# A change to a kernel

A Trainium2 kernel in raw Bass. Each change is traced through the code before it is run; then its result is given, and at the end why.

## The inputs

From the reference program:

~~~python
D_MODEL = 1024
BATCH = 1
SEQ = 512
DEPTH = 1
CHUNK = 64
Q_BLOCK = 128
EPS = 1e-6
POOL_WIDTH = D_MODEL // 4
POOL_WINDOWS = (2, 4, 8, 16)
POOL_GROUPS = len(POOL_WINDOWS)
POOL_GROUP = POOL_WIDTH // POOL_GROUPS
GLA_WIDTH = D_MODEL // 4
GLA_HEADS = 4
GLA_HEAD_DIM = GLA_WIDTH // GLA_HEADS
GLA_GATE_RANK = 16
GLA_TAU = 16.0
FOX_WIDTH = D_MODEL - POOL_WIDTH - GLA_WIDTH
FOX_HEAD_DIM = 64
FOX_HEADS = FOX_WIDTH // FOX_HEAD_DIM
D_FF = ((-(-8 * D_MODEL // 3)) + 255) // 256 * 256
IN_SIZES = (POOL_WIDTH,
            GLA_WIDTH, GLA_WIDTH, GLA_WIDTH, GLA_WIDTH,
            GLA_GATE_RANK,
            FOX_WIDTH, FOX_WIDTH, FOX_WIDTH,
            FOX_HEADS)
IN_WIDTH = sum(IN_SIZES)
MLA_HEADS = 8
MLA_NOPE = 64
MLA_ROPE = 32
MLA_V = 64
MLA_Q_RANK = 384
MLA_KV_RANK = 256
ROPE_BASE = 10000.0
MLA_WIDTH = MLA_HEADS * MLA_V
DSA_HEADS = 8
DSA_HEAD_DIM = 64
DSA_WIDTH = DSA_HEADS * DSA_HEAD_DIM
IDX_HEADS = 8
IDX_DIM = 32
TOPK_MAX = 256
REL_BUCKETS = 32
def setup_inputs(seed=0):
    out = dict(first_inputs(seed))
    for name, value in second_inputs(seed + 1).items():
        if name != "x":
            out[name + "_2"] = value
    return out
def setup_inputs(seed=0):
    import zlib
    import numpy as np
    out = dict(_drawn_inputs(seed))
    spreads = {}
    factors = {'ln1': 3.177,
     'b_a': 3.667,
     'gla_gn': 7.651,
     'ln2': 3.874,
     'norm_g_2': 4.293,
     'g_q_lat_2': 8.0,
     'g_kv_lat_2': 8.0}
    for name, (base, spread) in spreads.items():
        noise = np.random.default_rng([zlib.crc32(name.encode()), seed]).standard_normal(out[name].shape)
        drawn = base * np.exp(spread * noise) if base else spread * noise
        out[name] = __import__('jax').numpy.asarray(drawn.astype(out[name].dtype))
    for name, factor in factors.items():
        out[name] = (out[name] * factor).astype(out[name].dtype)
    return out
~~~

## The kernel

This version passes the check below. Parts that the changes do not touch are left out, as marked.

~~~python
from contextlib import ExitStack
import numpy as np
import concourse.bass as bass
from concourse import mybir
from concourse.alu_op_type import AluOpType as ALU
F32 = mybir.dt.float32
F32R = mybir.dt.float32r
BF16 = mybir.dt.bfloat16
ACT = mybir.ActivationFunctionType
AX = mybir.AxisListType.X
D = 1024
T = 512
# ... lines 13 to 20 left out
REL = 640
# ... lines 22 to 34 left out
def flat(tokens):
    out = []
    for t in tokens:
        if t is None:
            continue
        if isinstance(t, list):
            out += flat(t)
        else:
            out.append(t)
    return out
class Line:
    def __init__(self, sem, alone=False):
        self.sem, self.n, self.todo, self.seen, self.alone = sem, 0, [], {}, alone
    def waits(self, after):
        need = []
        for sem, value in flat(after):
            if self.seen.get(id(sem), 0) < value:
                self.seen[id(sem)] = value
                need.append((sem, value))
        return need
    def __call__(self, make, *after, tell=True):
        if self.alone and self.n:
            after = (*after, (self.sem, self.n))
        self.todo.append((self.waits(after), make, (self.sem, 1) if tell else None))
        if tell:
# ... lines 60 to 62 left out
    def dma(self, landing, make, *after):
        self.todo.append((self.waits(after), make, (landing.sem, 16)))
        landing.n += 16
        return (landing.sem, landing.n)
    def emit(self, eng):
        for need, make, tell in self.todo:
# ... lines 69 to 71 left out
            if tell:
                ins.then_inc(*tell)
# ... lines 74 to 78 left out
        self.ring, self.i, self.buf, self.free = ring, i, ring.bufs[i], free
    def release(self, *tokens):
        self.ring.free[self.i] = flat(tokens)
class Ring:
    def __init__(self, bufs, free=()):
        self.bufs, self.free, self.n = bufs, [list(free) for _ in bufs], 0
    def take(self):
        i = self.n % len(self.bufs)
        self.n += 1
        free = self.free[i]
        assert free is not None, "a buffer is taken before it was released"
        self.free[i] = None
        return Slot(self, i, free)
# ... lines 92 to 95 left out
def weave(main, side, per):
    due = 0.0
    live = True
    rates = per if isinstance(per, list) else [per]
# ... lines 100 to 109 left out
def build(nc, wall, xT, vecs, wa, wp, relb, cf, cph, coh, cb, scratch, outT):
    plan = []
    ctx = ExitStack()
    with ctx:
# ... lines 114 to 116 left out
        def at(name, shape, dt, off):
            return nc.alloc_sbuf_tensor_at(name, shape, dt, offset=off)
# ... lines 119 to 152 left out
        wa_sb = nc.alloc_sbuf_tensor_at("wa_sb", [16, 256], F32, offset=Rf_at)
        wp_sb = nc.alloc_sbuf_tensor_at("wp_sb", [128, 2, 128], F32, offset=Rf_at + KB)
        gmask = nc.alloc_sbuf_tensor_at("gmask", [128, 128], F32, offset=acc1_at)
        gones = nc.alloc_sbuf_tensor_at("gones", [128, 128], F32, offset=acc1_at + 512)
        R = place["at"]
        assert R + 92 * KB <= 229368, R + 92 * KB - 229368
        def sub(name, shape, dt, off):
            return at(name, shape, dt, R + int(off * KB))
# ... lines 161 to 180 left out
        g_S = sub("g_S", [128, 8, 128], F32, 76)
        g_at = sub("g_at", [128, 2, 4, 128], F32, 80)
        icnt = sub("icnt", [128, 2, T], F32, 84)
        rset = sub("rset", [128, T], F32, 88)
        p_u = sub("p_u", [128, 2, 16 + T], F32, 48)
        p_a = [sub(f"p_a{i}", [128, 2, 16 + T], F32, 52.25 + 4.25 * i) for i in range(2)]
        smz = sub("smz", [128, T], F32, 90)
        GH = sub("GH", [128, FH, T], F32R, 0)
        GL = sub("GL", [128, FH, T], F32R, 22)
        fg = [sub(f"fg{i}", [128, T], F32, 44 + 2 * i) for i in range(3)]
        fs = [sub(f"fs{i}", [128, T], F32, 50 + 2 * i) for i in range(3)]
        fa = [sub(f"fa{i}", [128, T], F32, 56 + 2 * i) for i in range(3)]
        i_q = sub("i_q", [128, 2, T], F32, 0)
        i_s = sub("i_s", [128, T], F32, 4)
# ... lines 195 to 201 stand in the diff
        LKL = sub("LKL", [128, 2, T], F32R, 32)
        b_qk = [sub(f"b_qk{i}", [128, 2, T], F32, 16 + 4 * i) for i in range(2)]
        b_v = sub("b_v", [128, 4, T], F32, 24)
        b_t = [sub(f"b_t{i}", [128, T], F32, 32 + 2 * i) for i in range(2)]
        YAH = sub("YAH", [128, 4, T], F32R, 36)
        YAL = sub("YAL", [128, 4, T], F32R, 44)
        a_q = [sub(f"a_q{i}", [128, T], F32, 52 + 4 * i) for i in range(4)]
        a_k = [sub(f"a_k{i}", [128, T], F32, 54 + 4 * i) for i in range(4)]
        a_v = sub("a_v", [128, 4, T], F32, 68)
        YBH = sub("YBH", [128, 4, T], F32R, 52)
        YBL = sub("YBL", [128, 4, T], F32R, 60)
        zb = [sub(f"zb{i}", [128, T], F32, 76 + 2 * i) for i in range(2)]
        Pc = [sub(f"Pc{i}", [128, T], F32, 80 + 2 * i) for i in range(2)]
        PTc = [sub(f"PTc{i}", [128, T], F32, 84 + 2 * i) for i in range(2)]
        RQ = sub("RQ", [128, T], F32, 88)
        RK = sub("RK", [128, T], F32, 90)
        oh = sub("oh", [32, REL], F32, 36)
        brow = sub("brow", [8, REL], F32, 39)
        MGH = sub("MGH", [128, 8, T], F32R, 0)
        MGL = sub("MGL", [128, 8, T], F32R, 16)
        bank = [ctx.enter_context(nc.psum_tensor(f"bank{i}", [128, 512], F32)) for i in range(8)]
        s_pe, s_act, s_dve, s_pool, s_sp = (sem(n) for n in ("pe", "act", "dve", "pool", "sp"))
        PE, AC, DV, PO, SP = Line(s_pe), Line(s_act), Line(s_dve), Line(s_pool, alone=True), Line(s_sp)
        stage_in = [Landing(sem(f"w_in{i}")) for i in range(NST)]
        nland = [0]
        def landing():
            nland[0] += 1
            return Landing(sem(f"land{nland[0]}"))
        dense_ring = Ring(bank[0:2])
        s_ring = Ring(bank[2:4])
        t_ring = Ring(bank[4:6])
        y_ring = Ring(bank[6:8])
        sq_ring = Ring(sqb)
        tmp_ring = Ring(tmpb)
        def mm(out, l, r, start, stop, *after, tell=False):
            return PE(lambda e: nc.tensor.matmul(out, l, r, start=start, stop=stop), *after, tell=tell)
        def act(out, in_, f, *after, bias=None, scale=None, acc=None):
            kw = {}
            if bias is not None:
                kw["bias"] = bias
            if scale is not None:
                kw["scale"] = scale
            if acc is not None:
                kw["accum_out"] = acc
            return AC(lambda e: nc.scalar.activation(out, in_, f, **kw), *after)
# ... lines 247 to 259 left out
        wst = {"ready": {}, "free": [None] * NW, "conv": 0, "dma": 0, "stage_free": [None] * NST,
               "landed": {}, "low": DV}
        def load_unit():
            u = wst["dma"]
            if u >= NU:
                return
            wst["dma"] += 1
            k = u % NST
            wst["landed"][u] = SP.dma(stage_in[k], lambda e: e.dma_start(WS[:, k, :], wall[u]),
                                      wst["stage_free"][k])
        def split_unit():
# ... lines 271 to 275 left out
            a = act(WH[:, j, :], WS[:, k, :], ACT.Copy, wst["landed"][u], wst["free"][j])
# ... lines 277 to 289 left out
        def next_tile(what):
            t = tile_no[0]
            tile_no[0] += 1
            plan.append(what)
# ... lines 294 to 304 left out
        def dense(mat, k0, column, rhs, done, steps=2, ring=None, later=None):
            slot = (ring or dense_ring).take()
            n = len(rhs)
            for k in range(n):
# ... lines 309 to 316 left out
                mm(slot.buf[:, :], wh, rh, first, False, slot.free if first else None, ready, tok)
                mm(slot.buf[:, :], wh, rl, False, False)
                tok2 = mm(slot.buf[:, :], wl, rh, False, last, tell=end)
# ... lines 320 to 327 left out
            else:
                later.append(lambda: slot.release(done(slot.buf, tok2)))
            yield
        def dense_tok(mat, ks, column, lhs, done):
# ... lines 332 to 335 left out
            for k in ks:
                a = next_tile((mat, k, column[:128]))
                b = next_tile((mat, k, column[128:]))
                starts.append(a[3])
                j, c = (a[3] // UT) % NW, (a[3] % UT) * 128
                tiles.append((WH[:, j, c:c + 256], WL[:, j, c:c + 256], a[2]))
            for tb in range(4):
                slot = dense_ring.take()
                cs = slice(tb * 128, tb * 128 + 128)
                for k, (wh, wl, ready) in enumerate(tiles):
                    hh, hl, tok = lhs[k]
                    first, last = k == 0, k == len(tiles) - 1
                    mm(slot.buf[:, 0:256], hh[:, cs], wh, first, False, slot.free if first else None,
                       ready, tok)
                    mm(slot.buf[:, 0:256], hh[:, cs], wl, False, False)
                    tok2 = mm(slot.buf[:, 0:256], hl[:, cs], wh, False, last, tell=last)
# ... lines 352 to 361 left out
        def split_act(hi, lo, src, g, *after, extra=None):
            if g is None:
                a = act(hi, src, ACT.Copy, *after)
                d = tt(DV, lo, src, f32(hi), ALU.subtract, a, *after)
            else:
                a = act(hi, src, ACT.Copy, *after, scale=g)
                d = stt(DV, lo, src, g, f32(hi), ALU.mult, ALU.subtract, a, *after)
            return d
        class Sum:
            def __init__(self, buf, free):
                self.buf, self.tok, self.free = buf, None, free
            def add(self, src, scale, *after, line=None):
                line = line or PO
                s = sq_ring.take()
                a = act(s.buf[:, :], src, ACT.Square, *after, s.free, scale=scale)
# ... lines 377 to 382 left out
        def total(sum_):
            slot = t_ring.take()
            tok = mm(slot.buf[:, :], ones[:, :], sum_.buf[:, :], True, True, sum_.tok, slot.free,
                     c_ones, tell=True)
            return slot, tok
        def total_tok(sums):
            slot = t_ring.take()
            for i, s in enumerate(sums):
                for tb in range(4):
                    last = i == len(sums) - 1 and tb == 3
                    tok = mm(slot.buf[:, 4 * i + tb:4 * i + tb + 1], s.buf[:, tb * 128:tb * 128 + 128],
                             ones[:, 0:1], True, True, s.tok, slot.free, c_ones, tell=last)
            return slot, tok
        def rsqrt(dst, src, n, *after):
            a = act(dst, src, ACT.Ln, *after, scale=1.0 / n, bias=eps[:, :])
# ... lines 398 to 400 left out
        vtok = SP.dma(landing(), lambda e: e.dma_start(V[:, :], vecs))
        x_in = []
        for c in range(NK):
            x_in.append(SP.dma(landing(), lambda e, c=c: e.dma_start(X[:, c, :], xT[:, c, :])))
            if c in (0, 2, 4):
                load_unit()
        lc = landing()
        SP.dma(lc, lambda e: e.dma_start(ident[:, :], cf[:, 0:128]))
        SP.dma(lc, lambda e: e.dma_start(RT[:, :], cf[:, 128:640]))
        SP.dma(lc, lambda e: e.dma_start(identb[:, :, :], cb))
        SP.dma(lc, lambda e: e.dma_start(gmask[:, :], cf[:, 640:768]))
        SP.dma(lc, lambda e: e.dma_start(gones[:, :], cf[:, 768:896]))
        SP.dma(lc, lambda e: e.dma_start(wa_sb[:, :], wa))
        SP.dma(lc, lambda e: e.dma_start(wp_sb[:, :, :], wp))
        SP.dma(lc, lambda e: e.dma_start(icnt[:, :, :], cph[:, 0:1024].rearrange("p (a n) -> p a n", a=2)))
        consts = SP.dma(lc, lambda e: e.dma_start(rset[:, :], cph[:, 1024:1536]))
        act(small[:, 0:1], eps[:, :], ACT.Copy, c_eps)
        sx = Sum(acc[0], None)
        h = []
        for c in range(NK):
            d = split_act(HH[:, c, :], HL[:, c, :], X[:, c, :], vec("ln1", c), x_in[c], vtok)
            h.append((HH[:, c, :], HL[:, c, :], d))
# ... lines 423 to 438 left out
        def out_scaled(dst, k):
            def done(b, tok):
                d = stt(DV, dst, b[:, :], float(k), Rb[:, :], ALU.mult, ALU.mult, tok, stat["b"])
                out_tok.append(d)
# ... lines 443 to 447 left out
        early = Ring([bank[0], bank[1], bank[6], bank[7]])
# ... lines 449 to 452 left out
        for k in range(NK):
            rh, rl, tok = h[k]
            for slot, (column, _) in zip(slots, firsts):
                wh, wl, ready, t = next_tile(("w_in", k, column))
                mm(slot.buf[:, :], wh, rh, k == 0, False, ready, tok)
                mm(slot.buf[:, :], wh, rl, False, False)
                slot.tok = mm(slot.buf[:, :], wl, rh, False, k == NK - 1, tell=True)
# ... lines 460 to 463 left out
        for slot, (_, dst) in zip(slots, firsts):
            slot.release(out_scaled(dst, 1.0)(slot.buf, slot.tok))
        dense_ring.free = early.free[0:2]
        y_ring.free = early.free[2:4]
# ... lines 468 to 486 left out
        lF = landing()
        tokF = dF
        for j in range(3):
# ... lines 490 to 494 left out
            for src, dst, row, mk in ((part, f_lq, 3 + j, m1), (neg, f_lk, j, m2)):
                for hh in range(2):
                    f_aug = SP.dma(lF, lambda e, src=src, dst=dst, row=row, hh=hh: e.dma_start(
                        dst[row:row + 97:32, hh, :], src[32 + 4 * hh:36 + 4 * hh, :]), dp, dn, mk)
        q2.release(tokF, dF)
        def gla_front(hp):
            gb = (g_bc0, g_b2)[hp]
            t1, t2 = tmp_ring.take(), sq_ring.take()
            slot = t_ring.take()
            tok = mm(slot.buf[:, :], wa_sb[0:16, hp * 128:hp * 128 + 128], smz[0:16, :], True, True,
                     sm_tok, consts, slot.free, tell=True)
            d1 = act(t1.buf[:, :], slot.buf[:, :], ACT.Abs, tok, t1.free, vtok, bias=vec("b_a", hp))
            d2 = ts(DV, t2.buf[:, :], slot.buf[:, :], vec("b_a", hp), 0.0, ALU.add, ALU.min, d1, t2.free)
            slot.release(d2)
            a = act(t1.buf[:, :], t1.buf[:, :], ACT.Exp, d1, scale=-1.0)
            a = act(t1.buf[:, :], t1.buf[:, :], ACT.Ln, a, bias=1.0)
            d = tt(DV, t2.buf[:, :], t2.buf[:, :], t1.buf[:, :], ALU.subtract, d2, a)
            t1.release(d)
# ... lines 513 to 515 left out
        def gla_pair(hp):
# ... lines 517 to 546 left out
            for tb in range(4):
                tok = PE(lambda e, tb=tb, b=slot.buf: nc.tensor.transpose(
                    b[:, tb * 128:tb * 128 + 128], g_kh[:, tb * 128:tb * 128 + 128], ident[:, :]),
                    dkh, slot.free, consts, tell=tb == 3)
            akt = act(g_kt[:, :, :].rearrange("p a n -> p (a n)"), slot.buf[:, :], ACT.Copy, tok)
# ... lines 552 to 554 left out
            for hl in range(2):
                slot = s_ring.take()
                for n in range(8):
                    r = slice(64 * hl, 64 * hl + 64)
                    o = slice(64 * (n % 2), 64 * (n % 2) + 64)
                    tok = mm(slot.buf[o, 64 * (n // 2):64 * (n // 2) + 64], g_ki[r, 64 * n:64 * n + 64],
                             g_qi[r, 64 * n:64 * n + 64], True, True, dk, dq, slot.free, tell=n == 7)
                slot.tok = tok
                for par in range(2):
                    o = slice(64 * par, 64 * par + 64)
                    src = slot.buf[o, 0:256].rearrange("p (n c) -> p n c", c=64)
                    dst = g_at[o, hl, :, 64 * par:64 * par + 64]
                    hi = gmask[o, 0:64].unsqueeze(1).broadcast_to([64, 4, 64])
                    lo = gmask[o, 64:128].unsqueeze(1).broadcast_to([64, 4, 64])
                    x1 = tt(DV, dst, src, hi, ALU.min, slot.tok, consts, g_zero)
                    datt.append(tt(DV, dst, dst, lo, ALU.max, x1))
# ... lines 571 to 573 left out
            for par in range(2):
                slot = s_ring.take()
                kv.append(slot)
                r = slice(64 * par, 64 * par + 64)
                for n4 in range(4):
                    tok = mm(slot.buf[:, n4 * 128:n4 * 128 + 128], g_kt[r, n4, :],
                             g_v[r, n4, hp * 128:hp * 128 + 128], True, True, akt, tok_gv, slot.free,
                             tell=n4 == 3)
# ... lines 582 to 584 left out
            for n in range(7):
                slot = kv[n % 2]
                nd = []
                for hl in range(2):
                    r = slice(64 * hl, 64 * hl + 64)
                    src = slot.buf[r, (n // 2) * 128 + 64 * hl:(n // 2) * 128 + 64 * hl + 64]
                    nd.append(stt(DV, g_S[r, n + 1, 64 * hl:64 * hl + 64], g_S[r, n, 64 * hl:64 * hl + 64],
                                  g_e[r, 64 * n + 63:64 * n + 64], src, ALU.mult, ALU.add, slot.tok, dS,
# ... lines 593 to 599 left out
            for n4 in range(4):
                cs = slice(n4 * 128, n4 * 128 + 128)
                for hl in range(2):
                    mm(slot.buf[64 * hl:64 * hl + 64, cs], g_v[:, n4, (2 * hp + hl) * 64:(2 * hp + hl) * 64 + 64],
                       g_at[:, hl, n4, :], True, False, datt, slot.free, tok_gv)
                for par in range(2):
                    n = 2 * n4 + par
                    tok = mm(slot.buf[:, 64 * n:64 * n + 64], g_S[:, n, :], g_qe[:, 64 * n:64 * n + 64],
                             False, par == 1, dS, dqe, tell=True)
# ... lines 609 to 614 left out
            tok = mm(ts_.buf[:, :], gones[:, :], sq.buf[:, :], True, True, a, ts_.free, g_ones, tell=True)
# ... lines 616 to 624 left out
        def gla_out():
            for hp in range(2):
                o = g_q[:, hp, :]
                d = tt(DV, o, o, g_g[:, hp, :], ALU.mult, g_last[hp], tok_gg[hp])
                e = split_act(MH[:, 2 + hp, :], ML[:, 2 + hp, :], o, None, d, f_aug)
# ... lines 630 to 644 left out
        def gla_products():
# ... lines 646 to 650 left out
            def v_out(b, tb, tok):
                a = act(g_v[:, tb, :], b[:, 0:256], ACT.Copy, tok, stat["t"], scale=rtok[:, tb:tb + 1])
                tok_gv.append(a)
# ... lines 654 to 659 left out
        def pool_means():
            z = [PO(lambda e, b=b: e.memset(b[:, :, 0:16], 0.0)) for b in (p_u, *p_a)]
            src, w = p_u, 1
            t = [pu_tok, z]
            C = slice(16, 16 + T)
            for step in range(4):
                dst = p_a[step % 2]
                t = tt(PO, dst[:, :, C], src[:, :, C], src[:, :, 16 - w:16 - w + T], ALU.add, t, p_tok)
# ... lines 668 to 672 left out
                src = dst
                p_tok.append(x2)
        def pool_out():
            for j in range(2):
                slot = t_ring.take()
                tok = mm(slot.buf[:, :], wp_sb[:, j, :], p_d[:, j, :], True, True, p_tok, slot.free, consts,
                         tell=True)
                t1 = tmp_ring.take()
                a = act(t1.buf[:, :], slot.buf[:, :], ACT.Copy, tok, t1.free, scale=vec("pool_scale", j))
                slot.release(a)
                e = split_act(MH[:, j, :], ML[:, j, :], t1.buf[:, :], None, a, f_aug)
                t1.release(e)
# ... lines 685 to 688 left out
        p_ring = Ring(Pb)
        pt_ring = Ring(PTb)
        st_ring = Ring([small[:, 4 * i:4 * i + 4] for i in range(8)])
        def attention(pairs, p_ring, pt_ring, yt_ring):
            to_b, to_c, to_d = [], [], []
            def step_b():
                u = to_b.pop(0)
                slot, pt = t_ring.take(), pt_ring.take()
                for kb in range(u["i"] + 1):
                    tok = PE(lambda e, kb=kb, b=slot.buf, p=u["p"]: nc.tensor.transpose(
                        b[:, kb * 128:kb * 128 + 128], p.buf[:, kb * 128:kb * 128 + 128], ident[:, :]),
                        u["exp"], slot.free, consts, tell=kb == u["i"])
                u["p"].release(tok)
                n = 128 * (u["i"] + 1)
                a = act(pt.buf[:, 0:n], slot.buf[:, 0:n], ACT.Copy, tok, pt.free)
                slot.release(a)
                u["pt"], u["moved"] = pt, a
                to_c.append(u)
            def step_c():
                u = to_c.pop(0)
                slot, pt = y_ring.take(), u["pt"]
                for kb in range(u["i"] + 1):
                    v_ap, v_tok = u["v"](kb)
                    tok = mm(slot.buf[:, 0:64], pt.buf[:, kb * 128:kb * 128 + 128], v_ap, kb == 0,
                             kb == u["i"], u["moved"], v_tok, slot.free, tell=kb == u["i"])
# ... lines 714 to 722 left out
                if hl == 1 and i == 3:
                    to_d.append((yt, d, u["finish"]))
            def step_d():
                yt, d, finish = to_d.pop(0)
                slot = t_ring.take()
                for i in range(4):
                    tok = PE(lambda e, i=i, b=slot.buf: nc.tensor.transpose(
                        b[:, i * 128:i * 128 + 128], yt.buf[:, i, :], ident[:, :]), d, slot.free, tell=i == 3)
                yt.release(tok)
                slot.release(finish(slot.buf, tok))
            for ready, begin in pairs:
                while not ready():
                    yield
                heads, finish = begin()
                yt = yt_ring.take()
                for hl, (scores_of, v_of) in enumerate(heads):
                    for i in range(4):
# ... lines 740 to 745 left out
                        if got[0] == "moved":
                            slot.release(got[1])
                            src = p.buf[:, 0:n]
                            d = ts(DV, nb, mx, -1.0, None, ALU.mult, None, got[1])
                        else:
                            src = slot.buf[:, 0:n]
                            d = DV(lambda e, nb=nb, src=src: e.tensor_reduce(nb, src, AX, ALU.max, negate=True),
                                   got[1], st.free)
                        a = act(p.buf[:, 0:n], src, ACT.Exp, d, p.free, bias=nb, scale=1.0, acc=l)
                        if got[0] != "moved":
                            slot.release(a)
                        to_b.append({"i": i, "hl": hl, "p": p, "exp": a, "st": st, "yt": yt, "v": v_of,
# ... lines 758 to 773 left out
        def causal(slot, i, which, tok):
            return mm(slot.buf[:, i * 128:i * 128 + 128], identb[:, 0, :], identb[:, which, :], False, True,
                      tell=True)
        fq_ring = Ring(f_qk)
        fox_in = {}
        fv_tok = []
        def fox_products(p):
# ... lines 781 to 783 left out
            def done(dst, k):
                def f(b, tok):
                    d = stt(DV, dst, b[:, :], k, Rb[:, :], ALU.mult, ALU.mult, tok, stat["b"], qk_free,
                            p_tok)
                    toks.append(d)
# ... lines 789 to 793 left out
        def fox_v(*halves):
            for c2 in halves:
                def v_out(b, tb, tok, c2=c2):
                    a = act(f_v[:, tb, c2 * 256:c2 * 256 + 256], b[:, 0:256], ACT.Copy, tok, stat["t"], p_tok,
                            scale=rtok[:, tb:tb + 1])
                    fv_tok.append(a)
                    return a
                yield from dense_tok("w_in", range(NK), cols(O_FV + 256 * c2, 256), h, v_out)
        def fox_pair(p):
            slot_in, tin = fox_in[p]
            def head(hl):
                hd = 2 * p + hl
                r = slice(64 * hl, 64 * hl + 64)
                fr_ = slice(32 * (hd % 4), 32 * (hd % 4) + 6)
                def scores(i, slot, pbuf, mx, free):
                    n = 128 * (i + 1)
                    qs = slice(i * 128, i * 128 + 128)
                    mm(slot.buf[:, 0:n], slot_in.buf[r, 0, qs], slot_in.buf[r, 1, 0:n], True, False, tin,
                       slot.free)
                    mm(slot.buf[:, 0:n], f_lq[fr_, hd // 4, qs], f_lk[fr_, hd // 4, 0:n], False, False, f_aug)
# ... lines 814 to 817 left out
                def v_of(kb):
                    return f_v[:, kb, hd * 64:hd * 64 + 64], fv_tok
                return scores, v_of
            def finish(b, tok):
                assert min(p, 1) in g_last
                t1 = tmp_ring.take()
                a = act(t1.buf[:, :], b[:, :], ACT.Copy, tok, t1.free)
                e = split_act(MH[:, 4 + p, :], ML[:, 4 + p, :], t1.buf[:, :], None, a, g_last["done"])
                t1.release(e)
# ... lines 827 to 846 left out
        yt_ring = Ring([sub(f"f_y{i}", [128, 4, 128], F32, 84 + 2 * i) for i in range(2)], p_tok)
# ... lines 848 to 850 left out
        def add_to_x(m, sum_, gname, hlist, more=None):
            def done(b, tok):
                d = tt(DV, X[:, m, :], X[:, m, :], b[:, :], ALU.add, tok)
                if sum_ is not None:
# ... lines 855 to 857 left out
                    e = split_act(HH[:, m, :], HL[:, m, :], X[:, m, :], gname(m), d, hold)
# ... lines 859 to 888 left out
        g_ring, sg_ring, a_ring = Ring(fg), Ring(fs), Ring(fa)
# ... lines 890 to 895 left out
        region = [(PE.sem, PE.n), (DV.sem, DV.n), (AC.sem, AC.n)]
        pending = {}
        gdown = None
        for half in range(2):
            gu = []
            for j in range(FH):
                col = (half * FH + j) * 128
                gs, ss, us = g_ring.take(), sg_ring.take(), a_ring.take()
                def gate_out(b, tok, gs=gs, ss=ss):
                    d = stt(DV, gs.buf[:, :], b[:, :], 0.5, Rb[:, :], ALU.mult, ALU.mult, tok, ffn["b"], gs.free,
                            region)
# ... lines 907 to 910 left out
                def up_out(b, tok, gs=gs, us=us, j=j):
# ... lines 912 to 914 left out
                    e = split_act(GH[:, j, :], GL[:, j, :], us.buf[:, :], None, q, gdown)
                    us.release(e)
                    gu.append((GH[:, j, :], GL[:, j, :], e))
# ... lines 918 to 931 left out
            else:
# ... lines 933 to 942 left out
                hold.append(gp)
# ... lines 944 to 947 left out
        region = [(PE.sem, PE.n), (DV.sem, DV.n), (AC.sem, AC.n)]
        b2 = {}
        def norm2():
            s1, k1 = total(sx)
            s2, k2 = total(sw)
            t1 = tmp_ring.take()
            a = act(t1.buf[:, :], s1.buf[:, :], ACT.Ln, k1, t1.free, region, scale=1.0 / D, bias=eps[:, :])
# ... lines 955 to 957 left out
            a2 = act(Rb[:, :], t1.buf[:, :], ACT.Exp, a, scale=-1.0)
# ... lines 959 to 963 left out
            b2["f"] = act(Rf[:, :], t1.buf[:, :], ACT.Exp, a, scale=-0.5)
            a = act(Rb[:, :], Rb[:, :], ACT.Ln, d, scale=1.0 / D, bias=eps[:, :])
            d = tt(DV, Rb[:, :], Rb[:, :], t1.buf[:, :], ALU.add, a)
            t1.release(d)
            a = act(rtok[:, 0:4], rtok[:, 0:4], ACT.Ln, dt, scale=1.0 / D, bias=eps[:, :])
            dt = tt(DV, rtok[:, 0:4], rtok[:, 0:4], rtok[:, 4:8], ALU.add, a)
            b2["b"] = act(Rb[:, :], Rb[:, :], ACT.Exp, d, scale=-0.5)
            b2["t"] = act(rtok[:, 0:4], rtok[:, 0:4], ACT.Exp, dt, scale=-0.5)
        def scaled(dst, k, rb=None, rows=slice(0, 128), after=None, box=None, key=None, both=None):
            def done(b, tok):
                d = stt(DV, dst, b[rows, :], k, (rb or Rb)[rows, :], ALU.mult, ALU.mult, tok, b2["b"], after,
                        region)
                if box is not None:
                    box[key] = d
                return d
            return done
        ix = {}
        early = Ring([bank[0], bank[1], bank[6], bank[7]])
# ... lines 982 to 988 stand in the diff
                  + cols(P_KR + 16, 16) + cols(P_KR, 16), h3,
                  scaled(i_s[:, :], 1.0, box=ix, key="s"), ring=early, later=waiting))
        gen = dense("w_in_2", 0, cols(P_QI), h3, scaled(i_q[:, 0, :], 32.0 ** -0.5, box=ix, key="q0"),
                    ring=early, later=waiting)
        next(gen)
        norm2()
        run(gen)
        run(dense("w_in_2", 0, cols(P_QI + 128), h3, scaled(i_q[:, 1, :], 32.0 ** -0.5, box=ix, key="q1"),
                  ring=early, later=waiting))
        for finish in waiting:
            finish()
        dense_ring.free, y_ring.free = early.free[0:2], early.free[2:4]
        dense_ring.n = y_ring.n = 0
        rel = {}
        def bias_rows():
            for c in range(2):
                s = t_ring.take()
                tok = mm(s.buf[0:8, 0:320], rbs[:, :], oh[:, 320 * c:320 * c + 320], True, True, ohk, s.free,
# ... lines 1007 to 1013 stand in the diff
                          region)
        ix["k"] = ktok
        t1, t2 = tmp_ring.take(), tmp_ring.take()
        d1 = tt(DV, t1.buf[64:96, :], i_s[64:96, :], RT[64:96, :], ALU.mult, ix["s"], consts, t1.free)
        d2 = tt(DV, t2.buf[64:96, :], i_s[96:128, :], RT[96:128, :], ALU.mult, t2.free)
        akr = []
        for s_ in range(4):
            akr.append(tt(DV, a_k[s_][64:96, :], t1.buf[64:96, :], t2.buf[64:96, :], ALU.add, d1, d2, region))
        akr = [tt(DV, a_k[s_][96:128, :], t1.buf[64:96, :], t2.buf[64:96, :], ALU.add, d1, d2, region)
               for s_ in range(4)][-1]
        t1.release(akr)
        t2.release(akr)
        off = {1: 0, 2: 256, 3: 640}
        tops = behind["gens"]
        behind["per"] = 1.1
        def index_scores():
            for i in (3, 2, 1):
# ... lines 1031 to 1033 left out
                for hd in range(8):
                    r = slice(32 * (hd % 4), 32 * (hd % 4) + 32)
                    slot = s_ring.take()
                    tok = mm(slot.buf[:, 0:n], i_q[r, hd // 4, i * 128:i * 128 + 128], i_k[r, 0:n], True, True,
                             ix["k"], ix[f"q{hd // 4}"], slot.free, tell=True)
# ... lines 1039 to 1041 left out
                    w = wi[:, i, hd:hd + 1]
                    if prev is None:
                        prev = ts(DV, sc, t.buf[:, 0:n], w, None, ALU.mult, None, a, ix["w"], region)
# ... lines 1045 to 1049 left out
                tops.append(top(i, n, sc, prev))
# ... lines 1051 to 1057 left out
        lq, lk_ = [], []
        def lat_out(c, hi, lo, gname, sum_, lst):
            def done(b, tok):
                t = tmp_ring.take()
                d = tt(DV, t.buf[:, :], b[:, :], Rb[:, :], ALU.mult, tok, b2["b"], t.free)
                s = sum_.add(t.buf[:, :], None, d)
                e = split_act(hi[:, c, :], lo[:, c, :], t.buf[:, :], vec(gname, c), d, region)
                t.release(e, s)
                lst.append((hi[:, c, :], lo[:, c, :], e))
                return d
            return done
        la = {}
        def latents():
            for c in range(2):
# ... lines 1072 to 1077 stand in the diff
                    kv_norm()
            yield from z_products(P_ZA, za_in, 0)
        def q_norm():
            s, k = total(slq)
            a, d = rsqrt(RQ[:, :], s.buf[:, :], 384, k, region)
            s.release(a)
            la["q"] = tt(DV, RQ[64:128, :], RQ[64:128, :], RT[64:128, :], ALU.mult, d)
            yield
        def kv_norm():
            s1, k1 = total(slk)
            s2, k2 = total_tok([slk])
            a1 = act(RK[:, :], s1.buf[:, :], ACT.Ln, k1, region, scale=1.0 / 256, bias=eps[:, :])
            a2 = act(rtok[:, 4:8], s2.buf[:, 0:4], ACT.Ln, k2, b2["t"], scale=1.0 / 256, bias=eps[:, :])
            s1.release(a1)
# ... lines 1092 to 1095 left out
        def mla_v(*halves):
            for c2 in halves:
                def v_out(b, tb, tok, c2=c2):
                    a = act(a_v[:, tb, c2 * 256:c2 * 256 + 256], b[:, 0:256], ACT.Copy, tok, la["t"], region,
                            scale=rtok[:, 4 + tb:5 + tb])
                    va_tok.append(a)
                    return a
                column = sum((cols(hd * 128 + 64, 64) for hd in range(4 * c2, 4 * c2 + 4)), ())
                yield from dense_tok("w_ukv_2", range(2), column, lk_, v_out)
        aq_ring = Ring(a_q)
        mla_in = {}
        z_ring = Ring(zb)
# ... lines 1108 to 1114 left out
        def mla_products(p):
            sl = yield from taken(aq_ring, 2)
            tk = []
            def q_out(slot):
                def f(b, tok):
                    d = stt(DV, slot.buf[:, :], b[:, :], 96.0 ** -0.5, RQ[:, :], ALU.mult, ALU.mult, tok, la["q"],
                            slot.free, region)
                    tk.append(d)
                    return d
                return f
            def k_out(b, tok):
                for hl in range(2):
                    r = slice(64 * hl, 64 * hl + 64)
                    d = tt(DV, a_k[sl[hl].i][0:64, :], b[r, :], RK[r, :], ALU.mult, tok, la["k"], sl[hl].free)
                    tk.append(d)
                return d
            for hl in range(2):
                hd = 2 * p + hl
                yield from dense("w_uq_2", 0, cols(96 * hd, 96) + cols(96 * hd + 80, 16) + cols(96 * hd + 64, 16),
                                 lq, q_out(sl[hl]))
            yield from dense("w_ukv_2", 0, cols(256 * p, 64) + cols(256 * p + 128, 64), lk_, k_out)
            if p:
                yield from z_products(P_ZA, za_in, p)
            mla_in[p] = (sl, tk)
        ya, yb = [None] * 4, [None] * 4
        def gated(p, hi, lo, lst, box):
            def finish(b, tok):
                z, ztok = box[p]
# ... lines 1143 to 1149 stand in the diff
            return finish
        def mla_pair(p):
            sl, tin = mla_in[p]
            def head(hl):
                hd = 2 * p + hl
                q, k = sl[hl].buf, a_k[sl[hl].i]
                def scores(i, slot, pbuf, mx, free):
                    n = 128 * (i + 1)
                    mm(slot.buf[:, 0:n], q[:, i * 128:i * 128 + 128], k[:, 0:n], True, False, tin, akr, slot.free)
                    tok = causal(slot, i, 2, None)
                    if i == 3:
                        sl[hl].release(tok)
                    return ("psum", tok)
                def v_of(kb):
                    return a_v[:, kb, hd * 64:hd * 64 + 64], va_tok
# ... lines 1165 to 1171 left out
        for tb in range(4):
            tok = PE(lambda e, tb=tb, b=s.buf: nc.tensor.transpose(
                b[:, 8 * tb:8 * tb + 8], i_s[32:40, tb * 128:tb * 128 + 128], ident[32:40, 32:40]),
                ix["s"], s.free, tell=tb == 3)
        ix["w"] = act(wi[:, :, :].rearrange("p a b -> p (a b)"), s.buf[:, 0:32], ACT.Copy, tok,
# ... lines 1177 to 1179 left out
        pc_ring, ptc_ring = Ring(Pc, region), Ring(PTc, region)
        yt3_free = [(PE.sem, PE.n), (DV.sem, DV.n), (AC.sem, AC.n), ktok]
        yt3_ring = Ring([sub(f"b_y{i}", [128, 4, 128], F32, 2 * i) for i in range(2)], yt3_free)
        b_ring = Ring(b_qk)
        dsa_in = {}
        bv_tok = []
        hold3 = []
        def dsa_v():
            hold3[:] = [(PE.sem, PE.n)]
            for c2 in range(2):
                def v_out(b, tb, tok, c2=c2):
                    a = act(b_v[:, tb, c2 * 256:c2 * 256 + 256], b[:, 0:256], ACT.Copy, tok, b2["t"], hold3,
                            scale=rtok[:, tb:tb + 1])
                    bv_tok.append(a)
                    return a
                yield from dense_tok("w_in_2", range(NK), cols(P_VB + 256 * c2, 256), h3, v_out)
# ... lines 1196 to 1222 stand in the diff
            yield from dense("w_in_2", 0, cols(P_QB + 128 * p), h3,
                             scaled(s.buf[:, 0, :], 0.125, after=[s.free, hold3], box=bx, key="q"))
            yield from dense("w_in_2", 0, cols(P_KB + 128 * p), h3,
                             scaled(s.buf[:, 1, :], 1.0, after=[s.free, hold3], box=bx, key="k"))
            dsa_in[p] = (s, [bx["q"], bx["k"]])
            yield from z_products(P_ZB, zb_in, p)
        def dsa_pair(p):
            s, tin = dsa_in[p]
            def head(hl):
                hd = 2 * p + hl
                r = slice(64 * hl, 64 * hl + 64)
                def scores(i, slot, pbuf, mx, free):
                    bs, bt = bias_in[hd]
                    n = 128 * (i + 1)
                    mm(slot.buf[:, 0:n], s.buf[r, 0, i * 128:i * 128 + 128], s.buf[r, 1, 0:n], True, False, tin,
                       slot.free)
                    if i == 0:
                        tok = causal(slot, 0, 2, None)
                    else:
                        tok = mm(slot.buf[:, 0:n], identb[:, 0, :], nmask[:, off[i]:off[i] + n], False, True,
                                 ix[f"m{i}"], tell=True)
                    d = DV(lambda e: e.tensor_tensor_reduce(
                        out=pbuf.buf[:, 0:n], in0=slot.buf[:, 0:n], in1=bs.buf[:, 512 - n:512], scale=1.0,
                        scalar=GONE, op0=ALU.add, op1=ALU.max, accum_out=mx), tok, bt, pbuf.free, free)
                    if i == 3:
                        bs.release(d)
# ... lines 1249 to 1256 stand in the diff
                    return b_v[:, kb, hd * 64:hd * 64 + 64], bv_tok
                return scores, v_of
# ... lines 1259 to 1270 stand in the diff
            ga = Ring(acc, held)
            rest = [lambda k=k: ya[k] for k in range(4)]
            for m in range(8):
                yield from gated_product(m, "w_o_a_2", P_GA, rest, ga.take(), a_half[m], held, a_toks)
        def dsa_ready():
            if 0 not in dsa_in or 0 not in zb_in:
                return False
            if tops and next(tops[0], "end") == "end":
                tops.pop(0)
            return not tops
        a_toks = []
        a_half = [sub(f"a_h{i}", [128, T], F32, at_) for i, at_ in enumerate((8, 10, 88, 90, 68, 70, 72, 74))]
        def gated_product(m, mat, col, y, g, q, free, toks):
# ... lines 1284 to 1288 left out
            def y_out(b, tok):
                d = stt(DV, q[:, :], g.buf[:, :], 1.0, b[:, :], ALU.add, ALU.mult, tok, bx["g"], free)
                g.release(d)
                toks.append(d)
# ... lines 1293 to 1300 left out
        gt = Ring([Pc[0], Pc[1], PTc[0], PTc[1]], late)
        mt = Ring(zb, late)
        merged = []
        for m in range(8):
# ... lines 1305 to 1307 left out
            e = split_act(MGH[:, m, :], MGL[:, m, :], q.buf[:, :], 0.5, d, late)
            q.release(e)
            merged.append((MGH[:, m, :], MGL[:, m, :], e))
# ... lines 1311 to 1315 left out
        for m in range(8):
            def done(b, tok, m=m):
# ... lines 1318 to 1323 left out
                if m < 3:
                    scaled_x.append(act(o_x[:, m, :], X[:, m, :], ACT.Copy, d, late, scale=vec("final_g_2", m)))
                return d
            if m == 7:
                act(small[:, 0:1], eps[:, :], ACT.Ln, late)
            run(dense("w_out_2", 0, cols(128 * m), merged, done))
        s = t_ring.take()
        mm(s.buf[:, :], ones[:, :], sx.buf[:, :], True, False, sx.tok, s.free)
        k = mm(s.buf[:, :], ones[:, :], last["q"].buf[:, :], False, True, last["t"], tell=True)
        a, b = rsqrt(Rb[:, :], s.buf[:, :], D, k)
        s.release(a)
        lout = landing()
        for m in range(8):
            if m in (0, 3, 6):
                c = m // 3
                d = tt(PO, o_x[:, c, :], o_x[:, c, :], Rb[:, :], ALU.mult, b, scaled_x[c])
                fin = SP.dma(lout, lambda e, c=c: e.dma_start(outT[:, c, :], o_x[:, c, :]), d)
                continue
# ... lines 1342 to 1348 stand in the diff
        assert tile_no[0] == NTILES, tile_no
        block = ctx.enter_context(nc.Block())
        @block.sync
        def _(eng):
            SP.emit(eng)
        @block.scalar
        def _(eng):
            AC.emit(eng)
        @block.vector
        def _(eng):
            DV.emit(eng)
        @block.gpsimd
        def _(eng):
            PO.emit(eng)
# ... lines 1363 to 1366 left out
def rope_table():
    half = 16
    freqs = np.float32(10000.0) ** (-np.arange(half, dtype=np.float32) / np.float32(half))
    ang = np.arange(T, dtype=np.float32)[:, None] * freqs.astype(np.float32)[None, :]
    cos, sin = np.cos(ang).T.astype(np.float32), np.sin(ang).T.astype(np.float32)
    out = np.ones((128, T), np.float32)
    out[64:80], out[80:96], out[96:112], out[112:128] = cos, cos, -sin, sin
    return out
def bucket_of(rel):
    nb, exact = 16, 8
    ret = (rel > 0).astype(np.int32) * nb
    n = np.abs(rel)
    nf = np.maximum(n, 1).astype(np.float32)
    large = exact + (np.log(nf / np.float32(exact)) / np.float32(np.log(128 / exact))
                     * np.float32(nb - exact)).astype(np.int32)
    large = np.minimum(large, nb - 1)
# ... lines 1383 to 1396 stand in the diff
        r = slice(64 * (g % 2), 64 * (g % 2) + 64)
        cph[r, 512 * (g // 2):512 * (g // 2) + 512] = np.float32(1) / np.minimum(t1, w).astype(np.float32)
    cph[:, 1024:1536] = (np.arange(T) % 64 != 0)
    coh = np.zeros((32, REL), np.float32)
    for n in range(REL - 1):
        coh[bucket_of(np.array(n - 127 - 384))[()], n] = 1.0
    coh[0, REL - 1] = 1.0
    from concourse import mybir as _mybir
    cb = np.zeros((128, 3, 128), np.float32)
    cb[:, 0] = np.eye(128)
    cb[:, 1] = np.where(p[None, :] <= p[:, None], 0.0, -BIG)
    cb[:, 2] = np.where(p[None, :] // 64 <= p[:, None] // 64, 0.0, -BIG)
    return cf, cph, coh, cb.astype(_mybir.dt.np(_mybir.dt.bfloat16))
def kernel(**inputs):
    import concourse.bacc as _bacc
    from concourse.bass_utils import run_bass_kernel_spmd as _run
    a = {k: np.asarray(v) for k, v in inputs.items()}
    nc = _bacc.Bacc("TRN2", target_bir_lowering=False, num_devices=1)
    arrays, order = {}, []
    def give(name, shape, dt):
        ap = nc.dram_tensor(name, shape, dt, kind="ExternalInput").ap()
        order.append(name)
        return ap
    NU = NTILES // UT
    wall = give("wall", (NU, 128, UT * 128), F32)
    xT = give("xT", (128, NK, T), F32)
    vecs = give("vecs", (128, NVEC), F32)
# ... lines 1424 to 1434 stand in the diff
    for t, (name, k, column) in enumerate(plan):
        if name is None:
            continue
        m = a[name][0]
        c = np.array(column)
        have = c >= 0
        w[t][:, have] = m[128 * k:128 * k + 128][:, c[have]]
    arrays["wall"] = np.ascontiguousarray(w.reshape(NU, UT, 128, 128).transpose(0, 2, 1, 3)).reshape(
        NU, 128, UT * 128)
    arrays["xT"] = np.ascontiguousarray(a["x"][0].T.reshape(NK, 128, T).transpose(1, 0, 2))
    v = np.zeros((128, NVEC), np.float32)
    for name, (at, n) in VEC.items():
        g = a[name].reshape(-1)
        if name == "b_f":
# ... lines 1449 to 1453 left out
    wpp = np.zeros((128, 2, 128), np.float32)
# ... lines 1455 to 1459 left out
    arrays["cf"], arrays["cph"], arrays["coh"], arrays["cb"] = constants()
# ... lines 1461 to 1463 left out
~~~

## The check

Each version is built for the chip and then run in the instruction-level simulator with its race detector on. The run must end, and the outputs must be finite and agree with the reference within bounds. A version can fail by a data race, a semaphore race, a deadlock, NaN or inf, wrong values, a read of memory that it has not written, or a refusal by the build. The simulator fills memory that was never written with NaN and refuses most reads of bytes that still belong to an earlier tile. The race detector takes semaphore waits and drains, with what follows from them, as order. Queue order serves between TensorE's matmuls and transposes, except in the row-tile case below; on another engine it does not order a compute instruction's write after an earlier compute instruction's read, whatever the distance. It also counts as data races, when nothing orders them, two engines on one PSUM bank and 32-partition quadrant, reads included; two matmuls from different row tiles of one tiling mode into one bank and quadrant; and two Pool instructions in which different Q7 cores both read or both write the same 16 partitions, the cores being counted from each operand's start partition. A wait on an engine's compute instruction covers its earlier compute instructions. Most reads of SBUF or PSUM bytes last written under another tensor's name are refused, padding included.

## Change 1, to the kernel above

~~~diff
--- before.py
+++ after.py
@@ -195,7 +195,6 @@
         i_k = sub("i_k", [128, T], F32, 6)
         score = sub("score", [128, 1152], F32, 8)
         nmask = sub("nmask", [128, 1152], BF16, 12.75)
-        flip = sub("flip", [128, 128], F32, 15.25)
         LQH = sub("LQH", [128, 3, T], F32R, 16)
         LQL = sub("LQL", [128, 3, T], F32R, 22)
         LKH = sub("LKH", [128, 2, T], F32R, 28)
@@ -982,7 +981,6 @@
         early.free = dense_ring.free + y_ring.free
         waiting = []
         lo_ = landing()
-        SP.dma(lo_, lambda e: e.dma_start(flip[:, :], cf[:, 896:1024]), region)
         SP.dma(lo_, lambda e: e.dma_start(oh[:, :], coh), region)
         ohk = SP.dma(lo_, lambda e: e.dma_start(rbs[:, :], relb), region)
         run(dense("w_in_2", 0, cols(P_KI, 32) + cols(P_WI, 8) + (-1,) * 24 + cols(P_KR, 32)
@@ -1007,7 +1005,13 @@
                          tell=True)
                 a = act(brow[:, 320 * c:320 * c + 320], s.buf[0:8, 0:320], ACT.Copy, tok, region)
                 s.release(a)
-            rel["sent"] = SP.dma(landing(), lambda e: e.dma_start(scratch, brow[:, :]), a)
+            rel["row"] = SP.dma(landing(), lambda e: e.dma_start(scratch[:, 0, :], brow[:, :]), a)
+        def bias_copies(*heads):
+            for hd in heads:
+                src = scratch[hd:hd + 1, 0, :]
+                src = bass.AP(tensor=src.tensor, offset=src.offset, ap=[[0, 127], [1, REL]])
+                rel[hd] = SP.dma(landing(), lambda e, hd=hd, src=src: e.dma_start(scratch[hd, 1:128, :], src),
+                                 rel["row"])
         lk = landing()
         for g in range(4):
             ktok = SP.dma(lk, lambda e, g=g: e.dma_start(i_k[32 * g:32 * g + 32, :], i_s[0:32, :]), ix["s"],
@@ -1072,6 +1076,7 @@
                 yield from dense("w_in_2", 0, cols(P_CKV + 128 * c), h3,
                                  lat_out(c, LKH, LKL, "g_kv_lat_2", slk, lk_))
             bias_rows()
+            bias_copies(0, 1)
             for c in range(3):
                 yield from dense("w_in_2", 0, cols(P_QL + 128 * c), h3, lat_out(c, LQH, LQL, "g_q_lat_2", slq, lq))
                 if c == 0:
@@ -1143,7 +1148,7 @@
                 t1 = tmp_ring.take()
                 d = tt(DV, t1.buf[:, :], b[:, :], z.buf[:, :], ALU.mult, tok, ztok, t1.free)
                 z.release(d)
-                e = split_act(hi[:, p, :], lo[:, p, :], t1.buf[:, :], None, d, region, rel["sent"])
+                e = split_act(hi[:, p, :], lo[:, p, :], t1.buf[:, :], None, d, region, rel["row"])
                 t1.release(e)
                 lst[p] = (hi[:, p, :], lo[:, p, :], e)
                 return d
@@ -1196,27 +1201,14 @@
         bias_in = {}
         t_land = [landing(), landing()]
         t_bias = Ring(b_t)
-        raw_ring = Ring([sub(f"raw{i}", [128, T], F32, 4 + 2 * i) for i in range(2)])
-        def dsa_row(hd):
-            if hd > 7:
-                return
-            raw = raw_ring.take()
-            src = scratch[hd:hd + 1, 0:T]
-            ap = bass.AP(tensor=src.tensor, offset=src.offset, ap=[[1, 128], [1, T]])
-            bt = SP.dma(t_land[hd % 2], lambda e, raw=raw, ap=ap: e.dma_start(raw.buf[:, :], ap), raw.free,
-                        rel["sent"])
-            bias_in[hd] = (raw, bt)
         def dsa_bias(hd):
             if hd > 7:
                 return
-            raw, bt = bias_in[hd]
             bs = t_bias.take()
-            slot = dense_ring.take()
-            tok = mm(slot.buf[:, :], flip[:, :], raw.buf[:, :], True, True, bt, ohk, slot.free, tell=True)
-            raw.release(tok, bt)
-            a = act(bs.buf[:, :], slot.buf[:, :], ACT.Copy, tok, bs.free, hold3)
-            slot.release(a)
-            bias_in[hd] = (bs, a)
+            src = scratch[hd:hd + 1, 0, :]
+            ap = bass.AP(tensor=src.tensor, offset=src.offset + 127, ap=[[REL - 1, 128], [1, T]])
+            bias_in[hd] = (bs, SP.dma(t_land[hd % 2], lambda e, bs=bs, ap=ap: e.dma_start(bs.buf[:, :], ap),
+                                      bs.free, rel[hd], hold3))
         def dsa_products(p):
             (s,) = yield from taken(b_ring)
             bx = {}
@@ -1249,8 +1241,6 @@
                         if hl == 1:
                             s.release(tok)
                     if i == 0:
-                        dsa_row(hd + 1)
-                    if i == 2:
                         dsa_bias(hd + 1)
                     return ("moved", d)
                 def v_of(kb):
@@ -1259,12 +1249,11 @@
             return [head(0), head(1)], gated(p, YBH, YBL, yb, zb_in)
         def mla_side():
             for p in range(1, 4):
+                bias_copies(2 * p, 2 * p + 1)
                 yield from mla_products(p)
             yield from dsa_v()
-            raw_ring.free = [list(f) for f in [yt3_free] * 2]
-            dsa_row(0)
+            dsa_bias(0)
             yield from dsa_products(0)
-            dsa_bias(0)
             for p in range(1, 4):
                 yield from dsa_products(p)
             held = [(DV.sem, DV.n)]
@@ -1342,7 +1331,7 @@
             m = {1: 3, 2: 4, 4: 5, 5: 6, 7: 7}[m]
             d = stt(DV, X[:, m, :], X[:, m, :], vec("final_g_2", m), Rb[:, :], ALU.mult, ALU.mult, b)
             fin = SP.dma(lout, lambda e, m=m: e.dma_start(outT[:, m, :], X[:, m, :]), d)
-        SP.todo.append(([fin, rel["sent"]], lambda e: None, None))
+        SP.todo.append(([fin, rel["row"], *(rel[hd] for hd in range(8))], lambda e: None, None))
         while tile_no[0] < NTILES:
             tile_no[0] += 1
             plan.append((None, 0, ()))
@@ -1383,14 +1372,13 @@
     return ret + np.where(n < exact, n, large)
 def constants():
     p = np.arange(128)
-    cf = np.zeros((128, 1024), np.float32)
+    cf = np.zeros((128, 896), np.float32)
     cf[:, 0:128] = np.eye(128, dtype=np.float32)
     cf[:, 128:640] = rope_table()
     keep = (p % 64)[:, None] <= np.arange(64)[None, :]
     cf[:, 640:704] = np.where(keep, np.float32(3.0e38), np.float32(0))
     cf[:, 704:768] = np.where(keep, np.float32(-3.0e38), np.float32(0))
     cf[:, 768:896] = (p[:, None] // 64 == p[None, :] // 64)
-    cf[:, 896:1024] = np.eye(128, dtype=np.float32)[::-1]
     cph = np.zeros((128, 1536), np.float32)
     t1 = np.arange(1, T + 1)
     for g, w in enumerate((2, 4, 8, 16)):
@@ -1424,11 +1412,11 @@
     wa = give("wa", (16, 256), F32)
     wp = give("wp", (128, 2, 128), F32)
     relb = give("relb", (32, 8), F32)
-    cf = give("cf", (128, 1024), F32)
+    cf = give("cf", (128, 896), F32)
     cph = give("cph", (128, 1536), F32)
     coh = give("coh", (32, REL), F32)
     cb = give("cb", (128, 3, 128), BF16)
-    scratch = nc.dram_tensor("scratch", (8, REL), F32, kind="Internal").ap()
+    scratch = nc.dram_tensor("scratch", (8, 128, REL), F32, kind="Internal").ap()
     outT = nc.dram_tensor("outT", (128, NK, T), F32, kind="ExternalOutput").ap()
     plan = build(nc, wall, xT, vecs, wa, wp, relb, cf, cph, coh, cb, scratch, outT)
     w = np.zeros((NTILES, 128, 128), np.float32)
~~~

### Trace

1. The hunks, in order.
 - `flip` (0.5 KiB at 15.25) is dropped, with its load. `lo_` now carries two DMAs.
 - `bias_rows` writes `scratch[:, 0, :]` and names the token `rel["row"]`. New `bias_copies(*heads)` does a DRAM-to-DRAM copy of row 0 into rows 1 to 127 of a head, one new landing each.
 - `latents` calls `bias_copies(0, 1)`.
 - `gated` waits `rel["row"]` in place of `rel["sent"]`.
 - `raw_ring` and `dsa_row` are dropped. `dsa_bias` becomes one DMA from `scratch[hd]` into `b_t`, with no matmul, PSUM slot or ACT copy.
 - `scores` calls `dsa_bias(hd + 1)` at i == 0 rather than at i == 2.
 - `mla_side` calls the other copies, and `dsa_bias(0)` before `dsa_products(0)`.
 - The final SP wait takes nine scratch tokens plus `fin`.
 - `cf` shrinks to 896 columns; `scratch` becomes (8, 128, REL).

2. `flip` and `lo_`. The remaining DMAs into `oh` and `rbs` give `ohk = (lo_.sem, 32)`, the full total of two increments of 16, so a wait for it cannot be met early. The removed DMA carried `region`, but `oh`'s DMA carries `region` too, ahead of `rbs` on SP. The printed loads from `cf` end at `cf[:, 768:896]`, within 896 columns. Closed.

3. Values of the bias tile. Before: `raw[p, j] = row[p + j]`, and the flip matmul gives `row[127 - i + j]` at partition i. After: the address is `offset + 127 + 639*p + j = 640*p + (127 - p + j)`, that is scratch row p, column 127 - p + j. For p = 0 the columns run 127 to 638; for p = 64, 63 to 574; for p = 127, 0 to 511. All lie in [0, 640), so no address leaves its row and the value is `row[127 - p + j]`. The last address is 127 + 127*639 + 511 = 81791, below 128*640 = 81920, so it stays inside the head. Identical values, closed.

4. Are all those bytes written? Row 0 comes from `brow[:, :]`, whose two ACT copies fill columns 0:320 and 320:640. `a` is the second, and a wait on it covers the first. Rows 1 to 127 come from `src` with `ap=[[0, 127], [1, REL]]`, shape [127, 640], matching `scratch[hd, 1:128, :]`. A source step of 0 is legal: the Trainium skill's DMA page says a source may repeat, and only the destination must name each element once; here it does. The lambda binds `hd=hd, src=src`, so the loop variable does not leak. There are 127 rows of 2560 bytes; even if all fall on one engine, that is far below 65,535 descriptors. Closed.

5. Order in DRAM. Two DMAs on one queue are not ordered, the same page warns, so waits are needed. The copy waits `rel["row"]` on SP. `dsa_bias` waits `rel[hd]`, whose DMA was issued after `rel["row"]` had arrived; SP itself also waited for it. Copies of different heads touch disjoint 81920-element blocks, and a read of head 0 during a copy of head 6 touches different blocks. Each copy has its own landing, so no increment of another DMA can meet its wait. Closed.

6. Does every `rel[hd]` exist in time? `bias_copies(0, 1)` directly follows `bias_rows()`. `mla_side` calls (2, 3), (4, 5), (6, 7) for p = 1, 2, 3, before `dsa_v` and so before `dsa_bias(0)`. `dsa_bias(8)` returns at once. Yes.

7. Ring `t_bias`, two slots. Head 0 takes slot 0. Head 0 at i == 0 takes slot 1 for head 1. Head 0 at i == 3 releases slot 0 with `d`. Head 1 at i == 0 takes slot 0 for head 2, already released. Middle: head 4 at i == 0 takes slot 1 for head 5, released by head 3 at i == 3. Last: head 6 at i == 0 takes slot 1 for head 7; head 7 asks for 8 and nothing is taken. `attention` runs `hl` then `i` in order, so the earlier call really precedes. The assert in `take` does not fire.

8. Semaphores `t_land[hd % 2]`, now waited by DVE directly. Could head 2's increments satisfy head 0's wait for 16? Head 2's DMA waits `bs.free`, the DVE `d` of head 0 at i == 3. That instruction follows DVE's own wait for `bt` = 16, made at i == 0. So head 0's DMA has landed in full before head 2's is issued; the same holds for 32, 48 and 64, and for the odd heads. Closed.

9. Memory under `b_t`: offsets 32 to 36 KiB, the same bytes as `LKL`. The DMA replaces an ACT writer and comes earlier in program order, before `dsa_products(0)`. Is every PE read of `LKL` covered? The DMA waits `hold3 = [(PE.sem, PE.n)]`, taken when `dsa_v` starts, after `mla_products(3)` has been yielded through. The last matmul of each dense group is told, so the value covers those reads. The call of `mla_v` is in left-out lines, but `dsa_v` itself writes `b_v` at 24 to 32 over `LKH`, which `mla_v` reads together with `LKL`; a `mla_v` later than `dsa_v` would already have lost its operand. DVE wrote `LKL` before those PE reads, so that write is ordered through PE. No other printed buffer of that phase lies at 32 to 36. The read by `tensor_tensor_reduce` is under the name `b_t`, waits `bt`, and uses columns 512 - n to 512 of 512 written ones. Closed.

10. Does an SP wait form a cycle, since weight loads queue behind `dsa_bias`? Each wait is a token of an instruction already created, and each queue keeps creation order. At the call, `bs.free`, `rel[hd]` and `hold3` all belong to earlier instructions, whose own weight loads were put on SP earlier. Creation order is thus a valid execution order; the cost is only delay. The same holds for the copies' wait on `rel["row"]`.

11. What leaves with the removed blocks? `raw` lay on 4 to 8 KiB over `i_s` and `i_k`; with no write there, its waits on `yt3_free` are not needed. `b_y` keeps `yt3_free` in its own ring. The removed matmul took a `dense_ring` slot; fewer takes change only the alternation of banks, and each later taker receives the last release of its slot.

12. `brow` at 39 to 41.5 lies inside `YAH` at 36 to 44. Only the row DMA reads it, and `split_act(..., region, rel["row"])` waits for that DMA before writing. The copies read DRAM alone, so nothing later needs `brow`. Closed.

13. Small legality. `bs.buf` [128, 512] matches the source [[639, 128], [1, 512]]. All DMAs of the change are plain float32 copies on SP. The internal tensor is 2.6 MB of HBM. Eight landings are added against the 256 semaphores on the core, of which some are reserved; the printed landings number a few dozen. The final wait names `fin`, the row and all eight copies, all defined.

14. Weighing. No fault was found. The riskiest access is the SP write into `b_t`, over `LKL` and on a shared landing; `bs.free, rel[hd], hold3` closes it. The skewed read closes by the `REL - 1` step with offset 127. Remaining doubt lies in left-out lines. The forecast is a pass.

Verdict before the run: it passes the check (chance of passing: 88 in 100).

### Result

The version passed the check.

## Why change 1 passed

A near version failed with a semaphore race:

~~~text
SemaphoreRace: SP (I-606) waits for semaphore $122 land15 >= 16, which can be met by SP (I-549) (incremented it to 16) and also by SP (I-586) (incremented it to 128): on hardware the wait may pass after either.
~~~

From that version to this one:

~~~diff
--- before.py
+++ after.py
@@ -1007,10 +1007,9 @@
                 s.release(a)
             rel["row"] = SP.dma(landing(), lambda e: e.dma_start(scratch[:, 0, :], brow[:, :]), a)
-            rel["all"] = landing()
         def bias_copies(*heads):
             for hd in heads:
                 src = scratch[hd:hd + 1, 0, :]
                 src = bass.AP(tensor=src.tensor, offset=src.offset, ap=[[0, 127], [1, REL]])
-                rel[hd] = SP.dma(rel["all"], lambda e, hd=hd, src=src: e.dma_start(scratch[hd, 1:128, :], src),
+                rel[hd] = SP.dma(landing(), lambda e, hd=hd, src=src: e.dma_start(scratch[hd, 1:128, :], src),
                                  rel["row"])
         lk = landing()
@@ -1333,5 +1332,5 @@
             d = stt(DV, X[:, m, :], X[:, m, :], vec("final_g_2", m), Rb[:, :], ALU.mult, ALU.mult, b)
             fin = SP.dma(lout, lambda e, m=m: e.dma_start(outT[:, m, :], X[:, m, :]), d)
-        SP.todo.append(([fin, rel["row"], rel[7]], lambda e: None, None))
+        SP.todo.append(([fin, rel["row"], *(rel[hd] for hd in range(8))], lambda e: None, None))
         while tile_no[0] < NTILES:
             tile_no[0] += 1
~~~

The copies into `scratch[hd, 1:128, :]` are the place where this could most easily have broken. All eight are issued on SP after `rel["row"]`, and none waits for another. The line that keeps them right is `rel[hd] = SP.dma(landing(), ...)`: each copy has its own semaphore, so the wait for `rel[hd]` in `dsa_bias` can be met only by that copy's 16.

The near version put all eight on `rel["all"]`. Its tokens were then 16, 32, up to 128 on one semaphore. The message fits: a wait for `land15 >= 16` could be met by I-549, which took it to 16, and by I-586, which took it to 128. Eight times 16 is 128, so I-586 is likely the copy of head 7, and the waiting I-606 likely the DMA of `dsa_bias(0)`.

The rule comes from the message and from the Trainium skill's DMA page: with two DMAs in flight on one semaphore, increments of a later one can fill the count before the earlier has landed.

`t_land[hd % 2]` is shared as well, but head 2's DMA waits `bs.free`, the DVE instruction that follows the wait for head 0's DMA.

On a chip. No chip run of this version is shown, and a pass in the simulator leaves that open.

The trace in hindsight. The forecast was right, and step 5 decided it: "Each copy has its own landing, so no increment of another DMA can meet its wait." The near version's message is the failure that sentence excludes. Step 8 closes the other shared semaphore by the chain through `bs.free`.

Recounted: 127 + 127*639 + 511 = 81791, below 81920; columns 127 to 638, 63 to 574 and 0 to 511 for partitions 0, 64 and 127; eight blocks of 327,680 bytes make 2.6 MB.

Step 9 rested partly on left-out lines, the call of `mla_v` and the other users of the bytes at 32 to 36 KiB; step 13's count of landings is an estimate. The pass settles both doubts for the simulator only.

To carry over. When a change adds several DMAs that are in flight together and are waited for one by one, check that each has its own semaphore, or that each later one is issued only after some wait has shown that the earlier one has landed.
